# A change to a kernel

A Trainium2 kernel in Tile. Each change is traced through the code before it is run; then its result is given, and at the end why.

## The inputs

From the reference program:

~~~python
D_MODEL = 1024
BATCH = 1
SEQ = 256
DEPTH = 2
HEAD_DIM = 64
BLOCK = 128
RMS_EPS = 1e-6
SWA_Q_HEADS = 8
SWA_KV_HEADS = 2
SWA_WINDOW = 128
FOX_HEADS = 8
SSM_EXPAND = 2
SSM_D_INNER = SSM_EXPAND * D_MODEL
SSM_HEAD_DIM = 64
SSM_HEADS = SSM_D_INNER // SSM_HEAD_DIM
SSM_GROUPS = 4
SSM_STATE = 128
SSM_CONV = 4
SSM_CHUNK = 128
D_FF = 2816
N_ATTN_LAYERS = (DEPTH + 1) // 2
N_SSM_LAYERS = DEPTH // 2
SWA_Q_W = SWA_Q_HEADS * HEAD_DIM
SWA_KV_W = SWA_KV_HEADS * HEAD_DIM
FOX_W = FOX_HEADS * HEAD_DIM
ATTN_SPLITS = np.cumsum([SWA_Q_W, SWA_KV_W, SWA_KV_W, FOX_W, FOX_W, FOX_W]).tolist()
ATTN_IN_W = SWA_Q_W + 2 * SWA_KV_W + 3 * FOX_W + FOX_HEADS
ATTN_OUT_W = SWA_Q_W + FOX_W
SSM_BC_W = SSM_GROUPS * SSM_STATE
SSM_CONV_W = SSM_D_INNER + 2 * SSM_BC_W
SSM_IN_W = SSM_D_INNER + SSM_CONV_W + SSM_HEADS
kernel_name = "hybrid_swa_fox_mamba2_macaron"
_first_inputs = setup_inputs
_narrow_inputs = setup_inputs
~~~

The reference program's inputs, by name, type and shape:

~~~text
x: float32 [1, 256, 1024]
ffn1_norm: float32 [2, 1024]
ffn1_w_gate: float32 [2, 1024, 2816]
ffn1_w_up: float32 [2, 1024, 2816]
ffn1_w_down: float32 [2, 2816, 1024]
mix_norm: float32 [2, 1024]
ffn2_norm: float32 [2, 1024]
ffn2_w_gate: float32 [2, 1024, 2816]
ffn2_w_up: float32 [2, 1024, 2816]
ffn2_w_down: float32 [2, 2816, 1024]
attn_w_in: float32 [1, 1024, 2312]
attn_forget_bias: float32 [1, 8]
swa_q_norm: float32 [1, 64]
swa_k_norm: float32 [1, 64]
swa_sinks: float32 [1, 8]
fox_q_norm: float32 [1, 64]
fox_k_norm: float32 [1, 64]
attn_w_out: float32 [1, 1024, 1024]
ssm_w_in: float32 [1, 1024, 5152]
ssm_conv_w: float32 [1, 4, 3072]
ssm_conv_b: float32 [1, 3072]
ssm_dt_bias: float32 [1, 32]
ssm_a_log: float32 [1, 32]
ssm_d_skip: float32 [1, 32]
ssm_norm: float32 [1, 2048]
ssm_w_out: float32 [1, 2048, 1024]
~~~

## The kernel

This version passes the check below.

~~~python
from contextlib import ExitStack
import concourse.bass as bass
import concourse.tile as tile
from concourse import mybir
from concourse.masks import make_identity
from concourse._compat import with_exitstack
F32 = mybir.dt.float32
F32R = mybir.dt.float32r
AF = mybir.ActivationFunctionType
ALU = mybir.AluOpType
AX = mybir.AxisListType
P = 128
S = 256
D = 1024
KT = D // P
DFF = 2816
NFT = DFF // P
HD = 64
EPS = 1e-6
BIG = 1.0e30
NB = 8
RAW = 4
PF = 3
TAIL = 4
L_N0, L_N1 = 6.5, 4.0
HIGH = 300
WARM = 6
CONV = 100
L_HEAD, L_FG, L_SM, L_PT = 7.0, 20.0, 5.0, 2.5
L_DT, L_GATE, L_S0, L_S1, L_S2, L_S3, L_SD = 12.0, 9.0, 3.0, 5.0, 1.0, 2.0, 6.0
WIN = 3
QNX = 0
QFX = 0
QAX = 0
QSX = 0
QGX = 0
TLS = False
L_F1, L_F2 = 0.0, 0.0
NCL = 16
SEGB = 1
C_FL = 0
C_DT = C_FL + KT * 32
C_CW = C_DT + KT * 32
C_CB = C_CW + 24 * 4
C_QA = C_CB + 24
C_KA = C_QA + 1
C_QF = C_KA + 1
C_KF = C_QF + 1
C_FB = C_KF + 1
C_DB = C_FB + 1
C_AL = C_DB + 1
NSM = C_AL + 1
class Weights:
    def __init__(self, nc, raw, hl, src):
        self.nc, self.raw, self.hl, self.src = nc, raw, hl, src
        self.n = src.shape[0]
        self.loaded = self.split = self.next = self.freed = 0
        self.raws, self.parts = {}, {}
    def load(self, upto):
        while self.loaded < min(upto, self.n):
            t = self.raw.tile([P, 1024], F32, tag="raw", name="raw")
            if self.loaded:
                self.nc.sync.dma_start(t, self.src[self.loaded])
            self.raws[self.loaded] = t
            self.loaded += 1
    def ahead(self, upto):
        upto = min(upto, self.freed + NB, self.n)
        while self.split < upto:
            u = self.split
            self.load(u + RAW)
            w = self.raws.pop(u)
            hi = self.hl.tile([P, 1024], F32R, tag="hi", name="hi")
            lo = self.hl.tile([P, 1024], F32R, tag="lo", name="lo")
            n = 1024 if u > 1 else 512 if u else 256
            for c in range(0, 1024, n):
                cs = slice(c, c + n)
                self.nc.scalar.copy(hi[:, cs], w[:, cs])
                self.nc.vector.tensor_tensor(lo[:, cs], w[:, cs], hi[:, cs].bitcast(F32), ALU.subtract)
            self.parts[u] = (hi, lo)
            self.split += 1
    def take(self):
        u = self.next
        self.next += 1
        self.ahead(u + 1 + PF)
        assert u < self.split
        return self.parts.pop(u)
    def free(self, n=1):
        self.freed += n
@with_exitstack
def tile_trunk(ctx, tc, x, wp, sm, gains, ssm_norm, sinks, dskip, out):
    nc = tc.nc
    QN, QF, QA, QS, QG = ((nc.sync, nc.scalar, nc.gpsimd)[q] for q in (QNX, QFX, QAX, QSX, QGX))
    V, A, G, T = nc.vector, nc.scalar, nc.gpsimd, nc.tensor
    cp = ctx.enter_context(tc.tile_pool(name="cp", bufs=1))
    raw = ctx.enter_context(tc.tile_pool(name="rawp", bufs=RAW))
    hl = ctx.enter_context(tc.tile_pool(name="hlp", bufs=NB))
    st = ctx.enter_context(tc.tile_pool(name="stp", bufs=4))
    ps = ctx.enter_context(tc.tile_pool(name="psp", bufs=4, space=bass.MemoryType.PSUM))
    pt = ctx.enter_context(tc.tile_pool(name="ptp", bufs=2, space=bass.MemoryType.PSUM))
    pb_ = ctx.enter_context(tc.tile_pool(name="pbp", bufs=2, space=bass.MemoryType.PSUM))
    dr = ctx.enter_context(tc.tile_pool(name="drp", bufs=1, space=bass.MemoryType.DRAM))
    def bank():
        return ps.tile([P, 512], F32, tag="mm", name="mm")
    def sbank():
        return pb_.tile([P, 512], F32, tag="sb", name="sb")
    def tbank():
        return pt.tile([P, 512], F32, tag="tp", name="tp")
    h = cp.tile([P, KT, S], F32, name="h")
    gn = cp.tile([P, 6 * KT], F32, name="gn")
    smt = cp.tile([P, NSM], F32, name="smt")
    W = Weights(nc, raw, hl, wp)
    nc.sync.dma_start(gn, gains)
    W.load(1)
    for a in ((h[:, 0:1, :], x[:, 0:1, :]), (W.raws[0][:, 0:512], wp[0, :, 0:512]),
              (h[:, 1:2, :], x[:, 1:2, :]), (h[:, 2:4, :], x[:, 2:4, :]),
              (W.raws[0][:, 512:], wp[0, :, 512:]), (h[:, 4:6, :], x[:, 4:6, :]),
              (h[:, 6:8, :], x[:, 6:8, :])):
        nc.sync.dma_start(*a)
    ident = cp.tile([P, P], F32, name="ident")
    make_identity(nc, ident)
    mhalf = cp.tile([P, 8], F32, name="mhalf")
    V.memset(mhalf, -0.5)
    one2 = cp.tile([P, 2], F32, name="one2")
    V.memset(one2, 1.0)
    A.activation(one2, one2, AF.Copy)
    xh = cp.tile([P, KT, S], F32R, name="xh")
    xl = cp.tile([P, KT, S], F32R, name="xl")
    bg, due, deps = [], {}, {}
    now = [0.0]
    def step(g):
        try:
            due[g] = now[0] + (next(g) or 0.0)
        except StopIteration:
            if g in bg:
                bg.remove(g)
    def post(*gens, delay=0.0, after=()):
        for g in gens:
            due[g] = now[0] + delay
            deps[g] = after
            bg.append(g)
    def tick(dt):
        now[0] += dt
        ready = [g for g in bg if not any(d in bg for d in deps[g])]
        for g in ready[:WIN]:
            if due[g] <= now[0]:
                step(g)
    def need(*gens):
        for g in gens:
            if g in bg:
                need(*deps[g])
            while g in bg:
                step(g)
    def split_evac(dh, dl, src):
        i = A.copy(dh, src)
        V.tensor_tensor(dl, src, dh.bitcast(F32), ALU.subtract)
        return i
    def rstd_of(ssq, n, add=None):
        r = st.tile([P, n], F32, tag="rstd", name="rstd")
        if add is None:
            G.tensor_scalar(r, ssq, EPS, None, ALU.add)
        else:
            G.tensor_scalar(r, ssq, add, EPS, ALU.add, ALU.add)
        G.tensor_tensor(r, r, mhalf[:, 0:n], ALU.pow)
        return r
    sqa = cp.tile([P, 512], F32, name="sqa")
    rn = {}
    def refresh(b, norm, sq=True):
        for k in (2 * b, 2 * b + 1):
            g = gn[:, norm * KT + k : norm * KT + k + 1]
            i = A.activation(xh[:, k, :], h[:, k, :], AF.Copy, scale=g)
            V.scalar_tensor_tensor(xl[:, k, :], h[:, k, :], g, xh[:, k, :].bitcast(F32),
                                   ALU.mult, ALU.subtract)
        if sq:
            squares(b)
        return i
    def squares(b):
        q = sqa if b == 0 else cp.tile([P, 512], F32, tag="sq", name="sqb", bufs=2)
        A.activation(q, h[:, 2 * b : 2 * b + 2, :].rearrange("p k c -> p (k c)"), AF.Square,
                     scale=1.0 / 32.0)
        if b:
            G.tensor_tensor(sqa, sqa, q, ALU.add)
        if b == 3:
            G.tensor_tensor(sqa[:, 0:S], sqa[:, 0:S], sqa[:, S : 2 * S], ALU.add)
    def norm_job():
        b = tbank()
        for t in range(2):
            for e in range(2):
                c = t * P + e * 64
                T.matmul(b[e * 64 : e * 64 + 64, 2 * t : 2 * t + 2], sqa[:, c : c + 64], one2,
                         start=True, stop=True)
        with tc.high_priority(offset=HIGH):
            r = st.tile([P, 2], F32, tag="rn", name="rn")
            V.tensor_scalar(r, b[:, 0:4:2], EPS, None, ALU.add)
            G.tensor_tensor(r, r, mhalf[:, 0:2], ALU.pow)
            scr = dr.tile([1, S], F32, tag="scr_n", name="scr_n", bufs=2)
            QN.dma_start(scr.rearrange("o (t p) -> p (o t)", t=2), r)
            rB = cp.tile([P, S], F32, tag="rB", name="rB", bufs=2)
            QN.dma_start(rB, scr.partition_broadcast(P)[:, 0, :])
        rn[0], rn[1] = r, rB
        yield
    def post_norm():
        j = norm_job()
        post(j, delay=L_N0)
        return j
    def rb2():
        return rn[1][:, None, :].broadcast_to([P, 2, S])
    def pairs(acc):
        return acc.rearrange("p (k c) -> p k c", k=2)
    def mm_a(acc, sh, sl_, wh, wl, start, stop):
        T.matmul(acc, sh, wh, start=start, stop=False)
        T.matmul(acc, sh, wl, start=False, stop=False)
        T.matmul(acc, sl_, wh, start=False, stop=stop)
    def mm_b(acc, wh, wl, mh, ml, start, stop):
        T.matmul(acc, wh, mh, start=start, stop=False)
        T.matmul(acc, wh, ml, start=False, stop=False)
        T.matmul(acc, wl, mh, start=False, stop=stop)
    def chunk(nk=2, nu=4):
        accs = [bank(), bank()]
        n = 1024 // nk
        for j in range(nu):
            wh, wl = W.take()
            for t in range(2):
                ts_ = slice(t * P, (t + 1) * P)
                for i in range(nk):
                    k = j * nk + i
                    ws = slice(i * n, (i + 1) * n)
                    mm_a(accs[t][:, 0:n], xh[:, k, ts_], xl[:, k, ts_], wh[:, ws], wl[:, ws],
                         k == 0, k == KT - 1)
                tick(1.3)
            W.free()
        return accs
    def pair_t(first=False):
        acc = bank()
        us = [None, None]
        runs = [(0, 0, 6), (1, 0, 6), (0, 6, 8), (1, 6, 8)] if first else [(0, 0, 8), (1, 0, 8)]
        for q, k0, k1 in runs:
            if us[q] is None:
                us[q] = W.take()
            wh, wl = us[q]
            for k in range(k0, k1):
                ks = slice(k * P, (k + 1) * P)
                mm_b(acc[:, q * S : (q + 1) * S], wh[:, ks], wl[:, ks], xh[:, k, :], xl[:, k, :],
                     (q, k) == (0, 0), (q, k) == (1, KT - 1))
                if k % 2:
                    tick(0.65)
            if k1 == KT:
                W.free()
        return acc
    def proj_out(order, hi_of, lo_of, scale, norm, before=None):
        accs = [bank() for _ in range(4)]
        n = len(order)
        def mm(u, i, b):
            k = order[i]
            for e in range(2):
                c = slice((2 * b + e) * P, (2 * b + e + 1) * P)
                mm_b(accs[b][:, e * S : (e + 1) * S], u[0][:, c], u[1][:, c], hi_of(k), lo_of(k),
                     i == 0 and e == 0, i == n - 1 and e == 1)
            tick(0.65)
        for i in range(n - TAIL):
            if before is not None:
                before(i)
            u = W.take()
            for b in range(4):
                mm(u, i, b)
            W.free()
        if before is not None:
            for i in range(n - TAIL, n):
                before(i)
        us = [W.take() for _ in range(TAIL)]
        for b in range(4):
            for q, i in enumerate(range(n - TAIL, n)):
                mm(us[q], i, b)
                if b == 3:
                    W.free()
            with tc.high_priority(offset=HIGH):
                for e in range(2 if norm is None and b == 3 else 1):
                    ks = slice(2 * b + e, 2 * b + e + 1) if norm is None and b == 3 else slice(2 * b, 2 * b + 2)
                    hv = h[:, ks, :].rearrange("p k c -> p (k c)")
                    w = hv.shape[1]
                    V.scalar_tensor_tensor(hv, accs[b][:, e * S : e * S + w], scale, hv,
                                           ALU.mult, ALU.add)
                    if norm is None:
                        nc.sync.dma_start(out[:, ks, :], h[:, ks, :])
                if norm is not None:
                    refresh(b, norm)
        return None if norm is None else post_norm()
    def ffn(nj, norm):
        with tc.tile_pool(name="ffp", bufs=1, reuse_waits="tile") as fp:
            hth = fp.tile([P, NFT, S], F32R, name="hth")
            htl = fp.tile([P, NFT, S], F32R, name="htl")
            for f in range(0, NFT, 2):
                g_ = pair_t(f == 0)
                u_ = pair_t()
                if f == 0:
                    need(nj)
                s_ = fp.tile([P, 512], F32, tag="sil", name="sil", bufs=2)
                V.tensor_tensor(pairs(s_), pairs(g_), rb2(), ALU.mult)
                A.activation(s_, s_, AF.Silu)
                hf_ = fp.tile([P, 512], F32, tag="hf", name="hf", bufs=2)
                V.tensor_tensor(pairs(hf_), pairs(u_), rb2(), ALU.mult)
                V.tensor_tensor(hf_, hf_, s_, ALU.mult)
                split_evac(hth[:, f : f + 2, :], htl[:, f : f + 2, :], pairs(hf_))
                if f == 10 and norm == 1:
                    nc.sync.dma_start(smt, sm)
            return proj_out(list(range(NFT)), lambda k: hth[:, k, :], lambda k: htl[:, k, :],
                            0.5, norm)
    def split_small(pool, c0, n, tag, bufs):
        a = pool.tile([P, 2, n], F32R, tag=tag, name="wsm", bufs=bufs)
        A.copy(a[:, 0, :], smt[:, c0 : c0 + n])
        V.tensor_tensor(a[:, 1, :], smt[:, c0 : c0 + n], a[:, 0, :].bitcast(F32), ALU.subtract)
        return a[:, 0, :], a[:, 1, :]
    def small_proj(w2):
        acc = bank()
        o = acc[0:32, 0:S]
        wh, wl = w2
        for k in range(KT):
            ksl = slice(k * 32, (k + 1) * 32)
            T.matmul(o, wh[:, ksl], xh[:, k, :], start=(k == 0), stop=False)
            T.matmul(o, wh[:, ksl], xl[:, k, :], start=False, stop=False)
            T.matmul(o, wl[:, ksl], xh[:, k, :], start=False, stop=(k == KT - 1))
        return o
    def log1p_exp(q, xb):
        l, e, u = q
        A.activation(e, xb, AF.Abs)
        i = A.activation(e, e, AF.Exp, scale=-1.0)
        V.tensor_scalar(u, e, 1.0, None, ALU.add)
        A.activation(l, u, AF.Ln)
        V.scalar_tensor_tensor(e, u, 1.0, e, ALU.subtract, ALU.subtract)
        V.reciprocal(u, u)
        V.tensor_tensor(e, e, u, ALU.mult)
        V.tensor_tensor(l, l, e, ALU.subtract)
        return i
    def attention(nj, norm):
        with ExitStack() as es:
            ap = es.enter_context(tc.tile_pool(name="atp", bufs=1, reuse_waits="tile"))
            kfT = ap.tile([P, 4, S], F32, name="kfT")
            qfT = ap.tile([P, 4, S], F32, name="qfT")
            qaT = ap.tile([P, 4, S], F32, name="qaT")
            kaT = ap.tile([P, 2, S], F32, name="kaT")
            vf = ap.tile([P, 2, 512], F32, name="vf")
            va = ap.tile([P, 2, P], F32, name="va")
            oh = ap.tile([P, 8, S], F32R, name="oh")
            ol = ap.tile([P, 8, S], F32R, name="ol")
            fbc = ap.tile([P, 8, S], F32, name="fbc")
            nb0 = ap.tile([P, 8, P], F32, name="nb0")
            fq = ap.tile([P, 2, 32], F32, name="fq")
            snk = ap.tile([P, 8], F32, name="snk")
            msk = ap.tile([P, 2, P], F32, name="msk")
            wfl = split_small(ap, C_FL, KT * 32, "wfl", 1)
            nc.sync.dma_start(snk, sinks.partition_broadcast(P))
            V.memset(msk, 0.0)
            G.affine_select(out=msk[:, 0, :], in_=msk[:, 0, :], pattern=[[1, P]],
                            compare_op=ALU.is_ge, fill=BIG, base=-1, channel_multiplier=-1)
            G.affine_select(out=msk[:, 1, :], in_=msk[:, 1, :], pattern=[[-1, P]],
                            compare_op=ALU.is_ge, fill=BIG, base=0, channel_multiplier=1)
            def head_norm(acc, nh, dst, gcol, t, dup=1):
                w = nh * HD
                sq = ap.tile([P, 512], F32, tag="sq", name="sq", bufs=2)
                A.activation(sq[:, 0:w], acc[:, 0:w], AF.Square, scale=rs8[:, t : t + 1])
                ssq = st.tile([P, 8], F32, tag="hss", name="hss")
                V.tensor_reduce(ssq[:, 0:nh], sq[:, 0:w].rearrange("p (n d) -> p n d", n=nh),
                                AX.X, ALU.add)
                r = rstd_of(ssq[:, 0:nh], nh)
                G.tensor_scalar(r, r, rn[0][:, t : t + 1], None, ALU.mult)
                av = acc[:, 0:w].rearrange("p (n d) -> p n d", n=nh)
                hv = ap.tile([P, 512], F32, tag="hv", name="hv", bufs=2)
                for q in range(dup):
                    o_ = hv[:, 0 : w * dup].rearrange("p (n q d) -> p n q d", n=nh, q=dup)[:, :, q, :]
                    V.tensor_tensor(o_, av, r[:, :, None].broadcast_to([P, nh, HD]), ALU.mult)
                yield L_HEAD
                b = tbank()
                nt = w * dup // P
                for k in range(nt):
                    T.transpose(b[:, k * P : (k + 1) * P], hv[:, k * P : (k + 1) * P], ident)
                A.activation(dst[:, 0:nt, t * P : (t + 1) * P],
                             b[:, 0 : nt * P].rearrange("p (k c) -> p k c", k=nt),
                             AF.Copy, scale=smt[:, gcol : gcol + 1])
                yield
            def forget(acc):
                q = ap.tile([32, 4, S], F32, name="fq4")
                xb, l, lf, one = (q[:, i, :] for i in range(4))
                V.tensor_tensor(xb, acc, rn[1][0:32, :], ALU.mult)
                V.tensor_scalar(xb, xb, smt[0:32, C_FB : C_FB + 1], None, ALU.add)
                log1p_exp((l, lf, one), xb)
                V.scalar_tensor_tensor(lf, xb, 0.0, l, ALU.min, ALU.subtract)
                G.memset(one, 1.0)
                cum = xb
                V.tensor_tensor_scan(cum, one, lf, 0.0, ALU.mult, ALU.add)
                scr = dr.tile([8, S], F32, name="scr_f")
                QF.dma_start(scr, cum[0:8, :])
                QF.dma_start(fbc, scr[None, :, :].partition_broadcast(P))
                yield L_FG
                b = tbank()
                for t in range(2):
                    T.transpose(b[:, t * 32 : (t + 1) * 32], cum[:, t * P : (t + 1) * P],
                                ident[0:32, 0:32])
                V.tensor_copy(fq, b[:, 0:64].rearrange("p (t c) -> p t c", t=2))
                yield L_F1
                V.tensor_tensor(nb0, fbc[:, :, 0:P], msk[:, 1:2, :].broadcast_to([P, 8, P]), ALU.add)
                V.tensor_tensor(fbc[:, :, P:S], fbc[:, :, P:S],
                                msk[:, 1:2, :].broadcast_to([P, 8, P]), ALU.add)
                yield
            def attend(fox, t, pairs):
                K = P * (t + 1)
                npr = len(pairs)
                qT = qfT if fox else qaT
                sc = [sbank(), sbank()]
                for q, j in enumerate(pairs):
                    for e in range(2):
                        rs = slice(e * HD, e * HD + HD)
                        kT_ = kfT[rs, j, 0:K] if fox else kaT[rs, j // 2, 0:K]
                        T.matmul(sc[e][:, q * K : (q + 1) * K], qT[rs, j, t * P : (t + 1) * P],
                                 kT_, start=True, stop=True)
                nh = 2 * npr
                pb = ap.tile([P, 2, 512], F32, tag="pb", name="pb", bufs=2)
                mx = st.tile([P, 2, 4], F32, tag="mx", name="mx")
                den = st.tile([P, 2, 4], F32, tag="den", name="den")
                for e in range(2):
                    sv = sc[e][:, 0 : npr * K].rearrange("p (n k) -> p n k", n=npr)
                    pv = pb[:, e, 0 : npr * K].rearrange("p (n k) -> p n k", n=npr)
                    if fox:
                        h0 = 2 * pairs[0] + e
                        nb = (fbc if t else nb0)[:, h0 : h0 + 2 * npr - 1 : 2, :]
                    else:
                        nb = msk.rearrange("p a b -> p (a b)")[:, None, S - K : S].broadcast_to([P, npr, K])
                    V.scalar_tensor_tensor(pv, sv, 0.125, nb, ALU.mult, ALU.subtract)
                for e in range(2):
                    pv = pb[:, e, 0 : npr * K].rearrange("p (n k) -> p n k", n=npr)
                    V.tensor_reduce(mx[:, e, 0:npr], pv, AX.X, ALU.max)
                if not fox:
                    h0 = 2 * pairs[0]
                    sk = snk[:, h0 : h0 + nh].rearrange("p (n e) -> p e n", e=2)
                    V.tensor_tensor(mx[:, :, 0:npr], mx[:, :, 0:npr], sk, ALU.max)
                nm = st.tile([P, 2, 4], F32, tag="nm", name="nm")
                if fox:
                    h0 = 2 * pairs[0]
                    fv = fq[:, t, h0 : h0 + nh].rearrange("p (n e) -> p e n", e=2)
                    V.tensor_tensor(mx[:, :, 0:npr], mx[:, :, 0:npr], fv, ALU.add)
                    V.tensor_tensor(nm[:, :, 0:npr], fv, mx[:, :, 0:npr], ALU.subtract)
                else:
                    V.tensor_scalar(nm[:, :, 0:npr], mx[:, :, 0:npr], -1.0, None, ALU.mult)
                for e in range(2):
                    for q in range(npr):
                        pq = pb[:, e, q * K : (q + 1) * K]
                        A.activation(pq, pq, AF.Exp, bias=nm[:, e, q : q + 1],
                                     accum_out=den[:, e, q : q + 1])
                if not fox:
                    es_ = st.tile([P, 2, 4], F32, tag="es", name="es")
                    V.tensor_tensor(es_[:, :, 0:npr], sk, mx[:, :, 0:npr], ALU.subtract)
                    A.activation(es_[:, :, 0:npr], es_[:, :, 0:npr], AF.Exp)
                    V.tensor_tensor(den[:, :, 0:npr], den[:, :, 0:npr], es_[:, :, 0:npr], ALU.add)
                rd = st.tile([P, 2, 4], F32, tag="rd", name="rd")
                V.reciprocal(rd[:, :, 0:npr], den[:, :, 0:npr])
                pv = pb[:, :, 0 : npr * K].rearrange("p e (n k) -> p e n k", n=npr)
                V.tensor_tensor(pv, pv, rd[:, :, 0:npr, None].broadcast_to([P, 2, npr, K]), ALU.mult)
                yield L_SM
                pT = ap.tile([P, 2, 512], F32, tag="pT", name="pT", bufs=2)
                for e in range(2):
                    b = tbank()
                    for k in range(npr * K // P):
                        T.transpose(b[:, k * P : (k + 1) * P], pb[:, e, k * P : (k + 1) * P], ident)
                    if e:
                        A.copy(pT[:, e, 0 : npr * K], b[:, 0 : npr * K])
                    else:
                        V.tensor_copy(pT[:, e, 0 : npr * K], b[:, 0 : npr * K])
                yield L_PT
                o = sbank()
                nk = K // P
                for q, j in enumerate(pairs):
                    for k in range(nk):
                        for e in range(2):
                            if fox:
                                c = (2 * j + e) * HD
                                v_ = vf[:, k, c : c + HD]
                            else:
                                v_ = va[:, k, (j // 2) * HD : (j // 2 + 1) * HD]
                            T.matmul(o[e * HD : (e + 1) * HD, q * P : (q + 1) * P], v_,
                                     pT[:, e, (q * nk + k) * P : (q * nk + k + 1) * P],
                                     start=(k == 0), stop=(k == nk - 1))
                kt0 = (4 if fox else 0) + pairs[0]
                split_evac(oh[:, kt0 : kt0 + npr, t * P : (t + 1) * P],
                           ol[:, kt0 : kt0 + npr, t * P : (t + 1) * P],
                           o[:, 0 : npr * P].rearrange("p (k c) -> p k c", k=npr))
                yield
            aqa = chunk()
            need(nj)
            rs8 = st.tile([P, 2], F32, tag="rs8", name="rs8")
            G.tensor_scalar(rs8, rn[0], 0.125, None, ALU.mult)
            qa_j = [head_norm(aqa[t], 8, qaT, C_QA, t) for t in range(2)]
            post(*qa_j)
            fg_j = forget(small_proj(wfl))
            post(fg_j)
            tick(2.6)
            aka = chunk(4, 2)
            for t in range(2):
                A.activation(va[:, t, :], aka[t][:, P : 2 * P], AF.Copy, scale=rn[0][:, t : t + 1])
            ka_j = [head_norm(aka[t], 2, kaT, C_KA, t, dup=2) for t in range(2)]
            post(*ka_j)
            swa = [attend(False, 0, [0, 1, 2, 3]), attend(False, 1, [0, 1]),
                   attend(False, 1, [2, 3])]
            akf = chunk()
            kf_j = [head_norm(akf[t], 8, kfT, C_KF, t) for t in range(2)]
            post(*kf_j)
            for j in kf_j:
                step(j)
            post(*swa, after=qa_j + ka_j)
            aqf = chunk()
            qf_j = [head_norm(aqf[t], 8, qfT, C_QF, t) for t in range(2)]
            post(*qf_j)
            for j in qf_j:
                step(j)
            avf = chunk()
            for t in range(2):
                A.activation(vf[:, t, :], avf[t], AF.Copy, scale=rn[0][:, t : t + 1])
            fd = qf_j + kf_j + [fg_j]
            fox = [attend(True, 0, [0, 1, 2, 3]), attend(True, 1, [0, 1]),
                   attend(True, 1, [2, 3])]
            need(*swa)
            post(*fox, after=fd)
            def before(i):
                if i >= 4:
                    need(*fox)
            return proj_out(list(range(8)), lambda k: oh[:, k, :], lambda k: ol[:, k, :],
                            1.0, norm, before)
    def ssm(nj, norm):
        with ExitStack() as es:
            sp = es.enter_context(tc.tile_pool(name="ssp", bufs=1, reuse_waits="tile"))
            CT = sp.tile([P, 4, S], F32, name="CT")
            BT = sp.tile([P, 4, S], F32, name="BT")
            yhl = {}
            db = sp.tile([P, 32], F32, name="db")
            dtn = sp.tile([P, 2, 32], F32, name="dtn")
            acn = sp.tile([P, 2, 32], F32, name="acn")
            dte = sp.tile([P, 32], F32, name="dte")
            eac = sp.tile([P, 32], F32, name="eac")
            mT = sp.tile([P, P], F32, name="mT")
            scr = dr.tile([32, S], F32, name="scr_a")
            wdt = split_small(sp, C_DT, KT * 32, "yb", 8)
            nc.sync.dma_start(db, dskip.partition_broadcast(P))
            V.memset(mT, 1.0)
            G.affine_select(out=mT, in_=mT, pattern=[[1, P]], compare_op=ALU.is_ge, fill=0.0,
                            base=0, channel_multiplier=-1)
            def dts(acc):
                q = sp.tile([32, 4, S], F32, tag="yb", name="dq4", bufs=8)
                xb, l, ad, one = (q[:, i, :] for i in range(4))
                V.tensor_tensor(xb, acc, rn[1][0:32, :], ALU.mult)
                V.tensor_scalar(xb, xb, smt[0:32, C_DB : C_DB + 1], None, ALU.add)
                first = log1p_exp((l, ad, one), xb)
                V.scalar_tensor_tensor(xb, xb, 0.0, l, ALU.max, ALU.add)
                dT, ac = xb, l
                ea = sp.tile([32, 1], F32, name="ea")
                with tc.issue_after(first.ins):
                    A.activation(ea, smt[0:32, C_AL : C_AL + 1], AF.Exp)
                V.tensor_scalar(ad, dT, ea, -1.0, ALU.mult, ALU.mult)
                G.memset(one, 1.0)
                for c in range(2):
                    cs = slice(c * P, (c + 1) * P)
                    V.tensor_tensor_scan(ac[:, cs], one[:, cs], ad[:, cs], 0.0, ALU.mult, ALU.add)
                QA.dma_start(scr, ac)
                de = sp.tile([32, P], F32, name="de")
                A.activation(de, ac[:, 0:P], AF.Exp, scale=-1.0, bias=ac[:, P - 1 : P])
                yield L_DT
                b = tbank()
                i32 = ident[0:32, 0:32]
                for t in range(2):
                    T.transpose(b[:, t * 32 : (t + 1) * 32], dT[:, t * P : (t + 1) * P], i32)
                    T.transpose(b[:, 64 + t * 32 : 96 + t * 32], ac[:, t * P : (t + 1) * P], i32)
                T.transpose(b[:, 128:160], de, i32)
                V.tensor_copy(dtn, b[:, 0:64].rearrange("p (t c) -> p t c", t=2))
                V.tensor_copy(acn, b[:, 64:128].rearrange("p (t c) -> p t c", t=2))
                V.tensor_copy(dte, b[:, 128:160])
                A.activation(eac, acn[:, 1, :], AF.Exp)
                yield
            def conv2(acc, cts, dsts):
                xr = sp.tile([P, 512], F32, tag="cvx", name="cvx", bufs=2)
                V.tensor_tensor(pairs(xr), pairs(acc), rb2(), ALU.mult)
                for q in range(2):
                    ct, dst = cts[q], dsts[q]
                    a_ = xr[:, q * S : (q + 1) * S]
                    o_ = sp.tile([P, S], F32, tag="cv", name="cv", bufs=2)
                    cw = smt[:, C_CW + ct * 4 : C_CW + ct * 4 + 4]
                    A.activation(o_, a_, AF.Identity, scale=cw[:, 3:4],
                                 bias=smt[:, C_CB + ct : C_CB + ct + 1])
                    for d_ in range(1, 4):
                        V.scalar_tensor_tensor(o_[:, d_:S], a_[:, 0 : S - d_], cw[:, 3 - d_ : 4 - d_],
                                               o_[:, d_:S], ALU.mult, ALU.add)
                    A.activation(dst, o_, AF.Silu)
            y1, ngs = {}, {}
            def ssd(g, xT):
                hs = slice(g * 8, g * 8 + 8)
                sg = sp.tile([P, 2, 8, P], F32, tag="seg", name="seg", bufs=SEGB)
                for c in range(2):
                    QS.dma_start(sg[:, c], scr[None, hs, c * P : (c + 1) * P].partition_broadcast(P))
                b = tbank()
                for c in range(2):
                    cs = slice(c * P, (c + 1) * P)
                    T.matmul(b[:, cs], BT[:, g, cs], CT[:, g, cs], start=True, stop=True)
                T.transpose(b[:, 256:384], BT[:, g, 0:P], ident)
                cb = sp.tile([P, 2, P], F32, tag="cb", name="cb", bufs=2)
                V.tensor_tensor(cb, b[:, 0:S].rearrange("p (c l) -> p c l", c=2),
                                mT[:, None, :].broadcast_to([P, 2, P]), ALU.mult)
                bn = sp.tile([P, P], F32, tag="bn", name="bn", bufs=2)
                A.copy(bn, b[:, 256:384])
                yield L_S0
                xd, yD = [], []
                yt = sp.tile([P, 2, 8, HD], F32, tag="yb", name="y1", bufs=8)
                xd = []
                for c in range(2):
                    b = tbank()
                    for k in range(4):
                        T.transpose(b[:, k * P : (k + 1) * P], xT[:, k, c * P : (c + 1) * P], ident)
                    bv = b.rearrange("p (n d) -> p n d", n=8)
                    A.copy(yt[:, c], bv)
                    xd_ = sp.tile([P, 8, HD], F32, tag="xd", name="xd", bufs=2)
                    V.tensor_tensor(xd_, bv, dtn[:, c, hs, None].broadcast_to([P, 8, HD]), ALU.mult)
                    G.tensor_tensor(yt[:, c], yt[:, c], db[:, hs, None].broadcast_to([P, 8, HD]), ALU.mult)
                    xd.append(xd_)
                    yield
                xe = sp.tile([P, 8, HD], F32, tag="xe", name="xe", bufs=2)
                V.tensor_tensor(xe, xd[0], dte[:, hs, None].broadcast_to([P, 8, HD]), ALU.mult)
                for c in range(2):
                    for q in range(8):
                        m = sg[:, c, q, :]
                        (V if c * 8 + q < NCL else G).tensor_scalar(
                            m, m, acn[:, c, g * 8 + q : g * 8 + q + 1], 0.0, ALU.subtract, ALU.min)
                A.activation(sg, sg, AF.Exp)
                for c in range(2):
                    V.tensor_tensor(sg[:, c], sg[:, c], cb[:, c : c + 1, :].broadcast_to([P, 8, P]), ALU.mult)
                    yield L_S1 + L_S2 * c
                bs = sbank()
                T.matmul(bs, bn, xe.rearrange("p n d -> p (n d)"), start=True, stop=True)
                sta = sp.tile([P, 512], F32, tag="sta", name="sta", bufs=1)
                A.copy(sta, bs)
                yield L_S3
                for c in range(2):
                    b = sbank()
                    for q in range(8):
                        for e in range(2):
                            es_ = slice(e * 64, e * 64 + 64)
                            T.matmul(b[es_, q * HD : (q + 1) * HD], sg[:, c, q, es_], xd[c][:, q, :],
                                     start=True, stop=True)
                    V.tensor_tensor(yt[:, c], yt[:, c], b.rearrange("p (n d) -> p n d", n=8), ALU.add)
                    yield
                b = sbank()
                T.matmul(b, CT[:, g, P:S], sta, start=True, stop=True)
                tmp = sp.tile([P, 8, HD], F32, tag="xe", name="tmp", bufs=2)
                V.tensor_tensor(tmp, b.rearrange("p (n d) -> p n d", n=8),
                                eac[:, hs, None].broadcast_to([P, 8, HD]), ALU.mult)
                V.tensor_tensor(yt[:, 1], yt[:, 1], tmp, ALU.add)
                y1[g] = yt
                yield
            def gate(g, t, sz):
                if t == 0:
                    yhl[g] = (sp.tile([P, 4, S], F32R, tag="yb", name="yh", bufs=8),
                              sp.tile([P, 4, S], F32R, tag="yb", name="yl", bufs=8))
                    ngs[g] = sp.tile([P, 512], F32, tag="ng", name="ng", bufs=1)
                    QG.dma_start(ngs[g], ssm_norm[:, g * 512 : (g + 1) * 512].partition_broadcast(P))
                yh, yl = yhl[g]
                y = y1[g][:, t].rearrange("p n d -> p (n d)")
                V.tensor_tensor(y, y, sz, ALU.mult)
                ssq = st.tile([P, 1], F32, tag="gss", name="gss")
                A.activation(sz, y, AF.Square, scale=512.0 ** -0.5, accum_out=ssq)
                r = rstd_of(ssq, 1)
                V.scalar_tensor_tensor(sz, y, r, ngs[g], ALU.mult, ALU.mult)
                yield L_GATE
                b = tbank()
                for k in range(4):
                    T.transpose(b[:, k * P : (k + 1) * P], sz[:, k * P : (k + 1) * P], ident)
                ts_ = slice(t * P, (t + 1) * P)
                split_evac(yh[:, :, ts_], yl[:, :, ts_],
                           b.rearrange("p (k c) -> p k c", k=4))
                yield
            def silu_z(accs):
                r = []
                for t in range(2):
                    s_ = sp.tile([P, 512], F32, tag="sz", name="sz", bufs=4)
                    A.activation(s_, accs[t], AF.Silu, scale=rn[0][:, t : t + 1])
                    r.append(s_)
                return r
            jobs, gates = [], []
            def pair(cts, dsts, first=False):
                acc = pair_t(first)
                if first:
                    need(nj)
                with tc.high_priority(offset=CONV):
                    conv2(acc, cts, dsts)
            for g in range(4):
                pair((16 + g, 20 + g), (BT[:, g, :], CT[:, g, :]), g == 0)
                if g == 0:
                    jd = dts(small_proj(wdt))
                    post(jd)
                    tick(2.6)
                if g > 1:
                    need(jobs[g - 2])
                xT = sp.tile([P, 4, S], F32, tag="xsT", name="xsT", bufs=2)
                for q in range(0, 4, 2):
                    pair((g * 4 + q, g * 4 + q + 1), (xT[:, q, :], xT[:, q + 1, :]))
                jobs.append(ssd(g, xT))
                post(jobs[g], delay=L_SD, after=[jd] + jobs[:g])
                az = chunk()
                if g > 1:
                    need(*gates[g - 2])
                sz = silu_z(az)
                gates.append([gate(g, t, sz[t]) for t in range(2)])
                post(*gates[g], after=[jobs[g]])
            def before(i):
                if i % 4 == 0:
                    need(*gates[i // 4])
            return proj_out(list(range(16)), lambda k: yhl[k // 4][0][:, k % 4, :],
                            lambda k: yhl[k // 4][1][:, k % 4, :], 1.0, norm, before)
    warm = tbank()
    for _ in range(WARM):
        T.matmul(warm[:, 0:P], ident, ident, start=True, stop=True)
    refresh(0, 0, False)
    W.ahead(1)
    refresh(1, 0, False)
    refresh(2, 0, False)
    W.ahead(2)
    last = refresh(3, 0, False)
    W.ahead(3)
    with tc.issue_after(last.ins):
        for b in range(4):
            squares(b)
    nj = post_norm()
    nj = ffn(nj, 1)
    nj = attention(nj, 2)
    nj = ffn(nj, 3)
    nj = ffn(nj, 4)
    nj = ssm(nj, 5)
    ffn(nj, None)
    assert W.next == W.n, (W.next, W.n)
def _pack(i):
    import numpy as np
    units = []
    def cols(w, c0, n):
        a = w[:, c0 : c0 + n].reshape(KT, P, n).transpose(1, 0, 2).reshape(P, KT * n)
        for j in range(KT * n // 1024):
            units.append(a[:, j * 1024 : (j + 1) * 1024])
    def rows(w, order):
        for k in order:
            units.append(w[k * P : (k + 1) * P, :])
    def ffn(nm, l):
        g, u, d = i[nm + "_w_gate"][l], i[nm + "_w_up"][l], i[nm + "_w_down"][l]
        for f in range(0, NFT, 2):
            for w in (g, u):
                for q in range(2):
                    cols(w, (f + q) * P, P)
        rows(d, range(NFT))
    ffn("ffn1", 0)
    w = i["attn_w_in"][0]
    cols(w, 0, 512)
    cols(w, 512, 256)
    cols(w, 1280, 512)
    cols(w, 768, 512)
    cols(w, 1792, 512)
    rows(i["attn_w_out"][0], range(8))
    ffn("ffn2", 0)
    ffn("ffn1", 1)
    w = i["ssm_w_in"][0]
    for g in range(4):
        for c in (4096 + g * P, 4608 + g * P):
            cols(w, c, P)
        for c in range(4):
            cols(w, 2048 + g * 512 + c * P, P)
        cols(w, g * 512, 512)
    rows(i["ssm_w_out"][0], range(16))
    ffn("ffn2", 1)
    wp = np.ascontiguousarray(np.stack(units))
    sm = np.zeros((P, NSM), np.float32)
    def padded(w, n, c):
        a = np.zeros((KT, P, 32), np.float32)
        a[:, :, 0:n] = w.reshape(KT, P, n)
        sm[:, c : c + KT * 32] = a.transpose(1, 0, 2).reshape(P, KT * 32)
    padded(i["attn_w_in"][0][:, 2304:2312], 8, C_FL)
    padded(i["ssm_w_in"][0][:, 5120:5152], 32, C_DT)
    sm[:, C_CW : C_CW + 96] = i["ssm_conv_w"][0].T.reshape(24, P, 4).transpose(1, 0, 2).reshape(P, 96)
    sm[:, C_CB : C_CB + 24] = i["ssm_conv_b"][0].reshape(24, P).T
    for nm, c in (("swa_q_norm", C_QA), ("swa_k_norm", C_KA), ("fox_q_norm", C_QF), ("fox_k_norm", C_KF)):
        sm[:, c] = np.concatenate([i[nm][0], i[nm][0]])
    sm[0:8, C_FB] = i["attn_forget_bias"][0]
    sm[0:32, C_DB] = i["ssm_dt_bias"][0]
    sm[0:32, C_AL] = i["ssm_a_log"][0]
    gains = np.stack([i["ffn1_norm"][0], i["mix_norm"][0], i["ffn2_norm"][0],
                      i["ffn1_norm"][1], i["mix_norm"][1], i["ffn2_norm"][1]])
    return {
        "x": np.ascontiguousarray(i["x"][0].T.reshape(KT, P, S).transpose(1, 0, 2)),
        "wp": wp,
        "sm": sm,
        "gains": np.ascontiguousarray(gains.reshape(6, KT, P).transpose(2, 0, 1).reshape(P, 6 * KT)),
        "ssm_norm": np.ascontiguousarray(i["ssm_norm"]),
        "sinks": np.ascontiguousarray(i["swa_sinks"]),
        "dskip": np.ascontiguousarray(i["ssm_d_skip"]),
    }
def kernel(**inputs):
    import numpy as _np
    import concourse.bacc as _bacc
    import concourse.tile as _tile
    from concourse import mybir as _mybir
    from concourse.bass_utils import run_bass_kernel_spmd as _run
    packed = _pack({k: _np.asarray(v) for k, v in inputs.items()})
    nc = _bacc.Bacc("TRN2", target_bir_lowering=False, num_devices=1)
    arrays, args = {}, []
    for name, a in packed.items():
        arrays[f"in_{name}_dram"] = a
        args.append(nc.dram_tensor(f"in_{name}_dram", a.shape, _mybir.dt.from_np(a.dtype), kind="ExternalInput").ap())
    args.append(nc.dram_tensor("out_0_dram", (P, KT, S), _mybir.dt.float32, kind="ExternalOutput").ap())
    with _tile.TileContext(nc, schedule_with_timeline_sim=TLS) as tc:
        tile_trunk(tc, *args)
    r = _run(nc, [arrays], core_ids=[0])
    o = r.results[0]["out_0_dram"]
    return _np.ascontiguousarray(o.transpose(2, 1, 0)).reshape(1, S, D)
~~~

## The check

Each version is built for the chip and then run in the instruction-level simulator with its race detector on. The run must end, and the outputs must be finite and agree with the reference within bounds. A version can fail by a data race, a semaphore race, a deadlock, NaN or inf, wrong values, a read of memory that it has not written, or a refusal by the build. The simulator fills memory that was never written with NaN and refuses most reads of bytes that still belong to an earlier tile. Tile gives a tile its slot at its first write; tiles of one tag take their slots in the order in which the code first writes them, while other ready work may be reordered; a deadlock over slots is found when the kernel is built.

## Change 1, to the kernel above

~~~diff
--- before.py
+++ after.py
@@ -36,7 +36,8 @@
 QGX = 0
 TLS = False
 L_F1, L_F2 = 0.0, 0.0
-NCL = 16
+NAC = 1
+XEP = 0
 SEGB = 1
 C_FL = 0
 C_DT = C_FL + KT * 32
@@ -531,6 +532,7 @@
             db = sp.tile([P, 32], F32, name="db")
             dtn = sp.tile([P, 2, 32], F32, name="dtn")
             acn = sp.tile([P, 2, 32], F32, name="acn")
+            nac = sp.tile([P, 2, 32], F32, name="nac")
             dte = sp.tile([P, 32], F32, name="dte")
             eac = sp.tile([P, 32], F32, name="eac")
             mT = sp.tile([P, P], F32, name="mT")
@@ -568,6 +570,7 @@
                 T.transpose(b[:, 128:160], de, i32)
                 V.tensor_copy(dtn, b[:, 0:64].rearrange("p (t c) -> p t c", t=2))
                 V.tensor_copy(acn, b[:, 64:128].rearrange("p (t c) -> p t c", t=2))
+                V.tensor_scalar(nac, acn, -1.0, None, ALU.mult)
                 V.tensor_copy(dte, b[:, 128:160])
                 A.activation(eac, acn[:, 1, :], AF.Exp)
                 yield
@@ -617,15 +620,20 @@
                     xd.append(xd_)
                     yield
                 xe = sp.tile([P, 8, HD], F32, tag="xe", name="xe", bufs=2)
-                V.tensor_tensor(xe, xd[0], dte[:, hs, None].broadcast_to([P, 8, HD]), ALU.mult)
+                (G if XEP else V).tensor_tensor(xe, xd[0], dte[:, hs, None].broadcast_to([P, 8, HD]), ALU.mult)
                 for c in range(2):
-                    for q in range(8):
-                        m = sg[:, c, q, :]
-                        (V if c * 8 + q < NCL else G).tensor_scalar(
-                            m, m, acn[:, c, g * 8 + q : g * 8 + q + 1], 0.0, ALU.subtract, ALU.min)
-                A.activation(sg, sg, AF.Exp)
+                    m = sg[:, c]
+                    if c < NAC:
+                        for q in range(8):
+                            A.activation(m[:, q, :], m[:, q, :], AF.Exp,
+                                         bias=nac[:, c, g * 8 + q : g * 8 + q + 1])
+                    else:
+                        V.tensor_tensor(m, m, acn[:, c, hs, None].broadcast_to([P, 8, P]), ALU.subtract)
+                        A.activation(m, m, AF.Exp)
                 for c in range(2):
-                    V.tensor_tensor(sg[:, c], sg[:, c], cb[:, c : c + 1, :].broadcast_to([P, 8, P]), ALU.mult)
+                    V.scalar_tensor_tensor(sg[:, c], sg[:, c], 1.0,
+                                           cb[:, c : c + 1, :].broadcast_to([P, 8, P]),
+                                           ALU.min, ALU.mult)
                     yield L_S1 + L_S2 * c
                 bs = sbank()
                 T.matmul(bs, bn, xe.rearrange("p n d -> p (n d)"), start=True, stop=True)
~~~

### Trace

1. The hunks in order.
- Constants: `NCL` goes; `NAC = 1` and `XEP = 0` arrive.
- `ssm`: new tile `nac` [P, 2, 32], pool `ssp`, own tag, one slot.
- `dts`, second part: one Vector `tensor_scalar` writes `nac` from `acn`.
- `ssd`: the `xe` product selects its engine through `XEP`.
- `ssd`: sixteen subtract-and-clamp instructions and one `Exp` over `sg` become eight biased `Exp` for c=0, and one broadcast subtract plus one `Exp` for c=1.
- `ssd`: the multiply by `cb` becomes `min(sg, 1.0) * cb`. Tags `seg`, `cb`, `xe`, `xd`, `yb` keep their allocations; no PSUM tile or explicit semaphore changes.

2. Names. Does anything still read `NCL`? Its only use was in the removed loop. `XEP` is 0, so `(G if XEP else V)` gives Vector, as before. `NAC` is read only in `if c < NAC`: c=0 takes the Scalar form, c=1 the Vector form.

3. Space. Does 256 B more fit, with the SSM phase rather full? Per partition:
- `cp`: h, xh, xl 24576; gn 192; smt 639 words, padded 2560; ident 512; mhalf 32; one2 32; sqa 2048; sq 4096; rB 2048. Sum 36096.
- `raw` 4×4096 = 16384; `hi` and `lo` 16×4096 = 65536. Sum 81920.
- `stp`: ten tags, four slots, 32 B each: 1280.
- `ssp`: CT and BT 8192; db 128; dtn 256; acn 256; nac 256; dte 128; eac 128; mT 512; yb 8×4096 = 32768; ea 32; de 512; cvx 4096; cv 2048; seg 8192; cb 2048; bn 1024; xd 4096; xe 4096; sta 2048; ng 2048; sz 8192; xsT 8192. Sum 89248.
The total is 36096 + 81920 + 1280 + 89248 = 208544 B. The Trainium skill's SBUF page gives about 208 KiB usable on trn2, so about 4,300 B remain. Any constants inside `make_identity` are not printed, but they would have to exceed 4 KiB to matter.

4. Who writes `nac` before it is read? `V.tensor_scalar(nac, acn, -1.0, None, ALU.mult)` follows the Vector copy that fills all 64 columns of `acn`. Both stand after `yield L_DT` in `dts`. The readers are in `ssd`, posted with `after=[jd] + jobs[:g]`. `tick` excludes a job whose dependency is still in `bg`, and `need` first runs `need(*deps[g])`. Therefore `nac` is traced before any `ssd` instruction. The Vector-to-Vector and Vector-to-Scalar dependencies are tile accesses, so Tile puts the waits in.

5. Indices. For g=0, c=0, q=0 the bias is `nac[:, 0, 0:1]`; for g=2, q=3 it is column 19; for g=3, q=7 it is column 31, the last. For c=1, `acn[:, 1, hs, None]` is [P, 8, 1], with hs running from 0:8 to 24:32, broadcast to [P, 8, P], equal to `m = sg[:, 1]`. Heads match the removed `g * 8 + q`.

6. Legality. An ACTIVATE takes a [P,1] pointer bias, and `m[:, q, :]` is [P, 128] in SBUF. The Vector subtract has two SBUF inputs starting at partition 0, so they share a quadrant. The `scalar_tensor_tensor` has immediate 1.0 and two SBUF tensors at partition 0, with the same three-dimensional `cb` broadcast as the old multiply. No narrow dtype or PSUM operand is involved.

7. Arithmetic on the kept half. Partition is s, free index is l, and `sg` holds ac[l] from `scr`. Scalar computes exp(ac[l] − ac[s]) with `nac = -acn`; negation is exact and a single fp32 add follows. Old code computed exp(min(d, 0)); new code computes min(exp(d), 1). Exp is monotone with exp(0)=1, so they agree. For l ≥ s, `ad` is negative (softplus times −exp(a_log)) and the scan falls, so d ≤ 0. The diagonal is 0 or a rounding residue, capped at 1.

8. What about l < s, where d is positive and the clamp used to precede `Exp`? At l=0, s=127 the value is the sum of 127 steps of dt·exp(a_log). With dt·A near 0.7 it passes 88, and `Exp` overflows to +inf. The draws of `ssm_a_log` and `ssm_dt_bias` are not printed, but that size is plausible. Does the inf reach anything? `ALU.min` with 1.0 turns it into 1.0, and the multiply by `cb`, where `mT` has set l < s to 0.0, gives 0. The order is `ALU.min, ALU.mult`, so inf·0 never forms. d itself is finite, so no inf − inf arises and no NaN. `sg` has no reader between `Exp` and that min. The matmuls read only capped values. An inf may exist briefly in `sg`; the stated check demands finite outputs, and whether the simulator also objects to an intermediate inf is not settled by the printed lines.

9. Races on `sg`. The DMAs write `sg[:, c]`, then eight disjoint in-place `Exp` on c=0 and subtract, `Exp` on c=1, then the Vector product. Each is a read-after-write or write-after-read on a tracked tile. Could the removal of one whole-tile `Exp` lose a wait? The old instruction joined both halves; now each half's product depends on its own writers, and the matmuls read `sg[:, c, q, es_]` after that product. The next group's DMA reuses the single `seg` slot only once the releases from all accessors have met, including the matmuls.

10. Slots and order. No tile is added inside `ssd`, first writes in `seg`, `xd`, `xe`, `yb` and `sta` keep their order, and the yields are at the same places. `nac` never rotates. No slot cycle arises. Scalar gains instructions, but Tile's waits follow accesses. Table sets: `Exp` was used here already, so placement of loads stays with the compiler.

11. Weighing. Buffers, indices, order and space close. The riskiest new access is the unclamped `Exp` on masked positions, which can overflow; `ALU.min, ALU.mult` against 1.0 and the zeroed `cb` closes it for values. What remains is a possible objection to inf on the way. The forecast is a pass, with E as the leading alternative.

Verdict before the run: it passes the check (chance of passing: 73 in 100).

### Result

The version produced NaN or inf.

~~~text
NonfiniteError: dt.float32@seg_8124_set:[[2048, 128], [1, 128]]_acted has 6905 nonfinite elements, 42.144775390625%
~~~

## Trying a fix

Step 8 found this overflow. `seg_8124` is `sg`; row step 2048 with 128 contiguous elements is one head's block, and `_acted` points to `Exp` output. The 6905 nonfinite values, 42.14% of 16384, fit among the 8128 positions l < s. The bound must come before `Exp`.

~~~diff
--- before.py
+++ after.py
@@ -624,4 +624,5 @@
                 for c in range(2):
                     m = sg[:, c]
+                    V.tensor_tensor(m, m, acn[:, c, hs, None].broadcast_to([P, 8, P]), ALU.min)
                     if c < NAC:
                         for q in range(8):
~~~

With min(ac[l], ac[s]) in place, both halves give `Exp` an argument of at most zero, so no value exceeds one, while positions l >= s keep their values. The biased `Exp` and the broadcast subtract stay. The new instruction uses the same operand shapes as the c=1 subtract, adds no tile and no bytes, and is ordered by tile accesses. The remaining risk is a second fault that the first one hid. Chance of passing: 93 in 100.

The patched version passed the check.

The run confirms that bounding the argument before `Exp` ends the report; the patched version was not run on a chip. The patch cures the overflow for both halves, though the pass does not prove its c=1 share alone. It gives up a c=0 half without Vector work before its activations: a Vector minimum over each half now precedes `Exp`. The later `ALU.min` against 1.0 has become redundant.

## Why change 1 failed

The rule that decides is the checker's: an activation's own output must be finite, even where the next instruction would remove the inf. It comes from "NaN or inf" in the check and from the message. Before the change, `ALU.min` with 0.0 ahead of `A.activation(sg, sg, AF.Exp)` protected these lines. By the printed arithmetic the inf would not have reached a matmul; what a chip does was not tried.

The trace in hindsight. Step 8 reached the right place and even the overflow to +inf, then let its verdict rest on whether inf reaches a reader. It wrote that "the stated check demands finite outputs" and left intermediates unsettled. The check's list of failures also says plainly "NaN or inf", without limiting it to the outputs. Step 11 then let `ALU.min, ALU.mult` close the risk "for values", which answers a different question.

Step 7's "they agree" holds for the final product, not for the intermediate.

The space sum in step 3 recounts correctly to 208544 B, leaving about 4,300 B, and the patched version adds no tile to it. Steps 4, 5 and 9 hold. No second fault showed once the patched version bounded the argument.

To carry over. When a change moves a clamp or mask from before an `Exp` to after it, bound the argument on the masked positions too, because this checker rejects inf in the activation's own output even if the next instruction would remove it.
